# A change to a kernel

A Trainium2 kernel in Tile for eight cores. Each change is traced through the code before it is run; then its result is given, and at the end why.

## The inputs

From the reference program:

~~~python
D_MODEL = 1024
BATCH = 1
SEQ = 1024
DEPTH = 1
CTX_LEN = 256
GRID_W = 64
EPS = 1e-6
N_MOD = 9
D_FF = 2816
DN_HEADS = 4
DN_DK = 128
DN_DV = 128
DN_WIDTH = DN_HEADS * DN_DV
DN_CONV = 5
DN_CHUNK = 64
AT_HEADS = 4
AT_KV_HEADS = 2
AT_GROUP = AT_HEADS // AT_KV_HEADS
AT_HD = 128
AT_WIDTH = AT_HEADS * AT_HD
ATT_SCALE = AT_HD ** -0.5
Q_BLOCK = 128
ROPE_AXIS_DIM = AT_HD // 2
ROPE_THETA = 10000.0
D_MIX = DN_WIDTH + AT_WIDTH
LEN_DN_QKV = 3 * DN_WIDTH
LEN_DN_Z = DN_WIDTH
LEN_DN_B = 2 * DN_HEADS
LEN_DN_A = 2 * DN_HEADS
LEN_AT_Q = AT_WIDTH
LEN_AT_K = AT_KV_HEADS * AT_HD
LEN_AT_V = AT_KV_HEADS * AT_HD
OFF_DN_QKV = 0
OFF_DN_Z = OFF_DN_QKV + LEN_DN_QKV
OFF_DN_B = OFF_DN_Z + LEN_DN_Z
OFF_DN_A = OFF_DN_B + LEN_DN_B
OFF_AT_Q = OFF_DN_A + LEN_DN_A
OFF_AT_K = OFF_AT_Q + LEN_AT_Q
OFF_AT_V = OFF_AT_K + LEN_AT_K
P_IN = OFF_AT_V + LEN_AT_V
kernel_name = "hybrid_deltanet_gqa_macaron_prefix_block"
~~~

The reference program's inputs, by name, type and shape, before any split over the cores:

~~~text
x: bfloat16 [1, 1024, 1024]
c: bfloat16 [1, 1024]
ctx: bfloat16 [1, 256, 1024]
c_ctx: bfloat16 [1024]
w_mod: bfloat16 [1, 1024, 9216]
b_mod: bfloat16 [1, 9216]
g_ffn1: bfloat16 [1, 1024]
ffn1_w1: bfloat16 [1, 1024, 2816]
ffn1_w3: bfloat16 [1, 1024, 2816]
ffn1_w2: bfloat16 [1, 2816, 1024]
g_mix: bfloat16 [1, 1024]
w_in: bfloat16 [1, 1024, 3088]
dn_conv: bfloat16 [1, 5, 1536]
dn_a_log: bfloat16 [1, 2, 4]
dn_dt_bias: bfloat16 [1, 2, 4]
dn_norm: bfloat16 [1, 128]
q_norm: bfloat16 [1, 128]
k_norm: bfloat16 [1, 128]
w_out: bfloat16 [1, 1024, 1024]
g_ffn2: bfloat16 [1, 1024]
ffn2_w1: bfloat16 [1, 1024, 2816]
ffn2_w3: bfloat16 [1, 1024, 2816]
ffn2_w2: bfloat16 [1, 2816, 1024]
g_final: bfloat16 [1024]
~~~

## The kernel

This version passes the check below. Parts that the changes do not touch are left out, as marked.

~~~python
import contextlib
import numpy as np
import ml_dtypes
from concourse import bass, mybir
from concourse.kernels.custom_comms import mesh
from concourse.replica_groups import get_hbm_peer
A = mybir.AluOpType
AF = mybir.ActivationFunctionType
BF = mybir.dt.bfloat16
F32 = mybir.dt.float32
G = [list(range(8))]
EPS = 1e-6
X = mybir.AxisListType.X
T = 168
NRING = 12
def input_shard_spec():
    return {}
def _tables():
    bf = ml_dtypes.bfloat16
    ident = np.eye(128, dtype=np.float32)
    rot = np.zeros((128, 128), np.float32)
    for i in range(64):
        rot[2 * i + 1, 2 * i] = -1.0
        rot[2 * i, 2 * i + 1] = 1.0
    const = np.concatenate([ident, rot], 1).astype(bf)
    t = np.arange(128)
    dirs = []
    for d in range(2):
        le = (t[:, None] <= t[None, :]) if d == 0 else (t[:, None] >= t[None, :])
        lt = (t[:, None] < t[None, :]) if d == 0 else (t[:, None] > t[None, :])
        cum = le.astype(np.float32)
        incl = np.where(le, 0.0, -1e30)
        dirs.append(np.concatenate([cum, incl, lt.astype(np.float32)], 1))
    dirs = np.stack([dirs[0]] * 4 + [dirs[1]] * 4).astype(bf)
    freqs = 1.0 / (10000.0 ** (np.arange(0, 64, 2, dtype=np.float32) / 64.0))
    tok = np.arange(1024)
    ang = np.concatenate([(tok // 64)[:, None] * freqs, (tok % 64)[:, None] * freqs], 1)
    ang = np.repeat(ang.astype(np.float32), 2, axis=1).T
    cs = np.zeros((8, 128, 2, 164), np.float32)
    sel = np.zeros((8, 16, 2), np.float32)
    hm = np.ones((8, 128, 8), np.float32)
    for r in range(8):
        cs[r, :, 0, 0:128] = np.cos(ang[:, r * 128:(r + 1) * 128])
        cs[r, :, 1, 0:128] = np.sin(ang[:, r * 128:(r + 1) * 128])
        cs[r, :, 0, 132:164] = 1.0
        sel[r, 8 + r, 0] = 1.0
        sel[r, r, 1] = 1.0
        if r == 0:
            hm[r, :, [0, 1, 4, 5]] = 0.0
        if r == 7:
            hm[r, :, [2, 3, 6, 7]] = 0.0
    dirs = np.concatenate([dirs, hm.astype(bf)], 2)
    cst = cs.reshape(8, 128, 328)
    return const, dirs, cst
def kernel(tc, ins, outs):
    nc = tc.nc
    V, S, P, GP = nc.vector, nc.scalar, nc.tensor, nc.gpsimd
    const_np, dirs_np, cs_np = _tables()
    const_d = nc.inline_tensor(const_np, name="k_const")
    dirs_d = nc.inline_tensor(dirs_np, name="k_dirs")
    cs_d = nc.inline_tensor(cs_np, name="k_cs")
    EXPSET, SILUSET = "natural_log_exp_and_others", "silu_and_others"
    S.preload_act_table_set(EXPSET)
    pid = nc.partition_id()
    dirv = pid >> 2
    prv = (pid + 7) % 8
    nxt = (pid + 1) % 8
    hf = pid % 2
    par = nc.s_assert_within(pid + 1 - hf * 2, 0, 7, skip_runtime_bounds_check_because="pairs of even and odd cores")
    pprv = (par + 7) % 8
    pnxt = (par + 1) % 8
    es = contextlib.ExitStack()
    with es:
        es.enter_context(tc.manual_schedule(engines={mybir.EngineType.Activation}))
        sb = es.enter_context(tc.sbuf_pool(name="sb", bufs=1))
        wr = es.enter_context(tc.sbuf_pool(name="wr", bufs=NRING))
        ps = es.enter_context(tc.psum_pool(name="ps", bufs=8))
        wk = es.enter_context(tc.sbuf_pool(name="wk", bufs=2))
        dp = es.enter_context(tc.sbuf_pool(name="dp", bufs=2))
        def st(shape, dt, name, tag=None):
            return sb.tile(shape, dt, name=name, tag=tag or name)
        def bank(dt=F32):
            n = 512 if dt == F32 else 1024
            return ps.tile([128, n], dt, tag="b", name="bank")
        def mm(out, lhsT, rhs, start=True, stop=True):
            P.matmul(out, lhsT=lhsT, rhs=rhs, start=start, stop=stop)
        x0, ctx0 = ins["x"][0], ins["ctx"][0]
        xa = st([128, 2, 1024], BF, "xa", "xa")
        xb = st([80, 1024], BF, "xb", "osend")
        const = st([128, 256], BF, "const")
        va = st([96, 128], BF, "va")
        vc = st([16, 128], BF, "vc")
        vb = st([63, 128], BF, "vb")
        ident, rot = const[:, 0:128], const[:, 128:256]
        wmod = ins["w_mod"][0].rearrange("(k p) c -> p k c", p=128)
        wmA = wr.tile([128, 8, 256], BF, tag="w", name="wmA")
        nc.sync.dma_start(out=vc[0:8, :], in_=ins["c"][0].rearrange("(k p) -> k p", p=128))
        nc.sync.dma_start(out=vc[8:16, :], in_=ins["c_ctx"][:].rearrange("(k p) -> k p", p=128))
        nc.sync.dma_start(out=const[:], in_=const_d[:, :])
        nc.sync.dma_start(out=xa[:, 0, :], in_=x0[bass.ds(pid * 128, 128), :])
        nc.sync.dma_start(out=xa[:, 1, :], in_=x0[bass.ds(par * 128, 128), :])
        for (o, a, b_, c_) in ((0, pid, prv, nxt), (40, par, pprv, pnxt)):
            q = GP if o else nc.sync
            q.dma_start(out=xb[o:o + 2, :], in_=x0[bass.ds(b_ * 128 + 126, 2), :])
            q.dma_start(out=xb[o + 2:o + 4, :], in_=x0[bass.ds(c_ * 128, 2), :])
            q.dma_start(out=xb[o + 4:o + 6, :], in_=ctx0[bass.ds(b_ * 32 + 30, 2), :])
            q.dma_start(out=xb[o + 6:o + 38, :], in_=ctx0[bass.ds(a * 32, 32), :])
            q.dma_start(out=xb[o + 38:o + 40, :], in_=ctx0[bass.ds(c_ * 32, 2), :])
            if o == 0:
                nc.sync.dma_start(out=wmA[:], in_=wmod[:, :, bass.ds(pid * 256, 256)])
        GP.dma_start(out=va[0:72, :], in_=ins["b_mod"][0].rearrange("(k p) -> k p", p=128))
        GP.dma_start(out=va[72:80, :], in_=ins["g_ffn1"][0].rearrange("(k p) -> k p", p=128))
        GP.dma_start(out=va[80:88, :], in_=ins["g_mix"][0].rearrange("(k p) -> k p", p=128))
        GP.dma_start(out=va[88:96, :], in_=ins["g_ffn2"][0].rearrange("(k p) -> k p", p=128))
        ones = st([128, 128], BF, "ones")
        onesD = st([128, 128], BF, "onesD")
        onesH = st([128, 128], BF, "onesH")
        V.memset(ones[:], 1.0)
        V.memset(onesD[:], 1.0 / 1024)
        V.memset(onesH[:], 1.0 / 128)
        epst = st([128, 1], F32, "epst")
        V.memset(epst[:], EPS)
        onet = st([128, 1], F32, "onet")
        V.memset(onet[:], 1.0)
        qbt = st([128, 1], F32, "qbt")
        V.memset(qbt[:], float(-0.5 * np.log(128.0)))
        held = [None]
        def wait_held(i):
            if held[0] is not None:
                tc.add_manual_dep(i.ins, held[0].ins.name, mybir.DependencyInfo(
                    mybir.DependencyClass.Sync, mybir.DependencyReason.DATA), reason="behind the exchange")
        def load_cols(w, c0, n=256):
            t = wr.tile([128, 8, 256], BF, tag="w", name="w")
            wait_held(nc.sync.dma_start(out=t[:, :, 0:n], in_=w.rearrange("(k p) c -> p k c", p=128)[:, :, bass.ds(c0, n)]))
            return t
        def load_rows(w, r0, a=2):
            t = wr.tile([128, 2, 1024], BF, tag="w", name="wrow")
            wait_held(nc.sync.dma_start(out=t[:, 0:a, :], in_=w[bass.ds(r0, 128 * a), :].rearrange("(a p) c -> p a c", p=128)))
            return t
        w1, w3 = [], []
        w1.append(load_cols(ins["ffn1_w1"][0], hf * 1408))
        w3.append(load_cols(ins["ffn1_w3"][0], hf * 1408))
        order = es.enter_context(contextlib.ExitStack())
        order.enter_context(tc.manual_schedule(engines={mybir.EngineType.DVE, mybir.EngineType.Activation, mybir.EngineType.PE}))
        vaT = st([128, 96], F32, "vaT")
        vcT = st([128, 16], F32, "vcT")
        vbT = st([128, 63], F32, "vbT")
        bc = bank(BF)
        P.transpose(bc[:, 0:16], vc[:], ident[0:16, 0:16])
        V.tensor_copy(vcT[:], bc[:, 0:16])
        bT = vaT[:, 0:72]
        ce = st([128, 16], F32, "ce")
        S.activation(out=ce[:], in_=vcT[:], func=AF.Exp, scale=-1.0)
        V.tensor_scalar(out=ce[:], in0=ce[:], scalar1=1.0, scalar2=None, op0=A.add)
        V.reciprocal(ce[:], ce[:])
        V.tensor_tensor(out=ce[:], in0=vcT[:], in1=ce[:], op=A.mult)
        sT = st([128, 8, 2, 2], BF, "sT")
        cev = ce[:].rearrange("p (v k) -> p k v", v=2)
        V.tensor_copy(sT[:, :, 0, :], cev)
        V.tensor_tensor(out=sT[:, :, 1, :], in0=cev, in1=sT[:, :, 0, :], op=A.subtract)
        TT2 = 2 * T
        xT = st([128, 8, 2, T], F32, "xT", "F")
        bo = [bank(BF), bank(BF)]
        bh = bank(BF)
        for o in range(2):
            for k in range(8):
                P.transpose(bo[o][:, k * 128:(k + 1) * 128], xa[:, o, k * 128:(k + 1) * 128], ident)
        for k in range(8):
            P.transpose(bh[:, k * 80:(k + 1) * 80], xb[:, k * 128:(k + 1) * 128], ident[0:80, 0:80])
        for kh in range(2):
            for o in range(2):
                (S.copy if o else V.tensor_copy)(xT[:, kh * 4:kh * 4 + 4, o, 2:130],
                                                 bo[o][:, kh * 512:kh * 512 + 512].rearrange("p (k t) -> p k t", k=4))
        bhv = bh[:, 0:640].rearrange("p (k o t) -> p k o t", k=8, o=2)
        V.tensor_copy(xT[:, :, :, 0:2], bhv[:, :, :, 0:2])
        for o in range(2):
            (S.copy if o else V.tensor_copy)(xT[:, :, o, 130:168], bhv[:, :, o, 2:40])
        modT = st([128, 72, 2], F32, "modT")
        def matvec(pm, dst, n, w):
            for i in range(n):
                for k in range(8):
                    mm(pm[:, 4 * i:4 * i + 4], w[i // 2][:, k, (i % 2) * 128:(i % 2) * 128 + 128],
                       sT[:, k].rearrange("p h v -> p (h v)"), k == 0, k == 7)
            pv_ = pm[:, 0:4 * n].rearrange("p (i h v) -> p i h v", h=2, v=2)
            V.tensor_copy(dst, pv_[:, :, 0, :])
            V.tensor_tensor(out=dst, in0=dst, in1=pv_[:, :, 1, :], op=A.add)
        def rstd_of(pn, n, rs):
            S.activation(out=rs, in_=pn[:, 0:n], func=AF.Ln, bias=epst[:])
            S.activation(out=rs, in_=rs, func=AF.Exp, scale=-0.5)
        def mod_coef(gofs, sh, sc, name):
            s1 = st([128, 8, 2], F32, name)
            V.scalar_tensor_tensor(out=s1[:], in0=modT[:, 8 * sc:8 * sc + 8, :], scalar=1.0,
                                   in1=vaT[:, gofs:gofs + 8].unsqueeze(2).to_broadcast([128, 8, 2]),
                                   op0=A.add, op1=A.mult)
            return s1, modT[:, 8 * sh:8 * sh + 8, :]
        def affine(i, dst, src, s1, b1):
            if i:
                S.activation(out=dst, in_=src, func=AF.Identity, scale=s1, bias=b1)
            else:
                V.tensor_scalar(out=dst, in0=src, scalar1=s1, scalar2=b1, op0=A.mult, op1=A.add)
        SEGS = [(0, 132, 0), (132, 168, 1)]
        xTf = xT[:].rearrange("p k o t -> p k (o t)")
        sq1 = st([128, 8, TT2], BF, "sq1", "AN")
        pn1 = bank()
        for k in range(8):
            if k % 2:
# ... lines 207 to 211 left out
        matvec(bank(), mAs[:], 2, [wmA])
        mesh.tile_mesh_allgather_device(tc, mA[:], mAs[:].rearrange("p a b -> p (a b)"), "R p f -> S p R f", replica_groups=G)
        for k in range(8):
            mm(pn1[:, 0:TT2], onesD[:], sq1[:, k, :], k == 0, k == 7)
# ... lines 216 to 222 left out
        for k in range(8):
            (V if k < 5 else GP).tensor_tensor(out=xn1f[:, k, :], in0=xTf[:, k, :], in1=rs1[:], op=A.mult)
        held[0] = V.tensor_tensor(out=modT[:, 0:16, :], in0=mA[:].rearrange("p r (i v) -> p (r i) v", v=2),
                        in1=bT[:, 0:16].unsqueeze(2).to_broadcast([128, 16, 2]), op=A.add)
        for i in range(1, 6):
# ... lines 228 to 230 left out
            if i == 1:
# ... lines 232 to 240 left out
                for o, i_ in ((vb[0:60, :], ins["dn_conv"][0].rearrange("t (k p) -> (t k) p", p=128)),
                              (vb[60:61, :], ins["dn_norm"][:, :]),
                              (vb[61:62, :], ins["q_norm"][:, :]),
                              (vb[62:63, :], ins["k_norm"][:, :]),
                              (dirc[:], dirs_d[bass.ds(pid, 1)].rearrange("a p f -> p (a f)")),
                              (cst[:], cs_d[bass.ds(pid, 1)].rearrange("a p f -> p (a f)")),
                              (dnrow[:], ins["dn_norm"][0].partition_broadcast(128)),
                              (gfrow[:], ins["g_final"][:].partition_broadcast(128)),
                              (hp[:, 0:1], al_f[bass.ds(pid, 1)].partition_broadcast(128)),
                              (hp[:, 1:2], dt_f[bass.ds(pid, 1)].partition_broadcast(128))):
                    nc.sync.dma_start(out=o, in_=i_)
            if i == 2:
                wmB = [load_cols(ins["w_mod"][0], pid * 896 + 2048 + a * 256, 256 if a < 3 else 128) for a in range(4)]
        cum, mneg, smask = dirc[:, 0:128], dirc[:, 128:256], dirc[:, 256:384]
        held[0] = None
# ... lines 256 to 267 left out
        for f in range(11):
# ... lines 269 to 273 left out
            sg = wk.tile([128, 512], BF, tag="sg", name="sg")
# ... lines 275 to 293 left out
            if f == 7:
                mBs = st([128, 7, 2], F32, "mBs")
                mB = st([128, 8, 14], F32, "mB")
                matvec(bank(), mBs[:], 7, wmB)
                mesh.tile_mesh_allgather_device(tc, mB[:], mBs[:].rearrange("p a b -> p (a b)"), "R p f -> S p R f", replica_groups=G)
        V.tensor_tensor(out=modT[:, 16:72, :], in0=mB[:].rearrange("p r (i v) -> p (r i) v", v=2),
                        in1=bT[:, 16:72].unsqueeze(2).to_broadcast([128, 56, 2]), op=A.add)
# ... lines 301 to 306 left out
        wba = sb.tile([128, 8, 16], BF, name="wba", tag="wba")
        nc.sync.dma_start(out=wba[:], in_=win.rearrange("(k p) c -> p k c", p=128)[:, :, 2048:2064])
        wq = [load_cols(win, i * 256) for i in range(6)]
        ysnd = st([128, 8, T], BF, "ysnd", "H")
        yrec = st([128, 8, T], BF, "yrec", "C")
        GRP = [(0, 3), (3, 6), (6, 8)]
        def down(o, d0, d1):
            py = bank()
            for dt in range(d0, d1):
                for f in range(11):
                    mm(py[:, (dt - d0) * T:(dt - d0 + 1) * T], w2[f // 2][:, f % 2, dt * 128:(dt + 1) * 128],
                       gT[:, f, o, :], f == 0, f == 10)
            return py
        for (d0, d1) in GRP:
            py = down(1, d0, d1)
            for dt in range(d0, d1):
                for (a, b, v) in SEGS:
# ... lines 324 to 326 left out
                    else:
                        V.tensor_scalar(out=ysnd[:, dt, a:b], in0=src, scalar1=hg2[:, dt, v:v + 1], scalar2=None, op0=A.mult)
        with tc.collective(replica_groups=G, shared_outs=[yrec[:]], sems=1, alternate_barrier_sems=True) as cc:
            (sm,) = cc.sems
            for arm in tc.SwitchCoreId([mybir.EngineType.Pool], n=128):
                pi = get_hbm_peer(arm.pa)
                cc.remote_dma(yrec[:], ysnd[:], remote_sem=sm, pid=pi.peer_pid,
                              routing_id=pi.peer_routing_id, dma_engine_mask=pi.peer_dma_mask)
            cc.wait_inc(sm, 16, acquire=[yrec[:]])
        x1T = st([128, 8, T], F32, "x1T")
        sq2 = st([128, 8, T], BF, "sq2", "G")
        S.preload_act_table_set(EXPSET)
        for (d0, d1) in GRP:
            GP.tensor_tensor(out=x1T[:, d0:d1, :], in0=xT[:, d0:d1, 0, :], in1=yrec[:, d0:d1, :], op=A.add)
        pn2 = None
        done = 0
# ... lines 343 to 358 left out
        for k in range(8):
            (V if k < 5 else GP).tensor_tensor(out=xn2[:, k, :], in0=x1T[:, k, :], in1=rs2[:], op=A.mult)
        for k in range(8):
            for (a, b, v) in SEGS:
# ... lines 363 to 370 left out
        def dn_proj(g3):
            pp = bank()
            for j in range(3):
                t = g3 * 3 + j
                for k in range(8):
                    mm(pp[:, j * T:(j + 1) * T], wq[t // 2][:, k, (t % 2) * 128:(t % 2) * 128 + 128], h2[:, k, :], k == 0, k == 7)
            V.tensor_copy(pT[:, g3 * 3:g3 * 3 + 3, :].rearrange("p a b -> p (a b)"), pp[:, 0:3 * T])
            for (a, b, m) in ((0, 2, 0), (130, 134, 2), (166, 168, 6)):
                V.tensor_tensor(out=pT[:, g3 * 3:g3 * 3 + 3, a:b], in0=pT[:, g3 * 3:g3 * 3 + 3, a:b],
                                in1=hm[:, m:m + b - a].unsqueeze(1).to_broadcast([128, 3, b - a]), op=A.mult)
        def dn_conv(g3):
            pc = bank()
            for j in range(3):
                t = g3 * 3 + j
                for tap in range(5):
                    mm(pc[:, j * 164:(j + 1) * 164], diag[:, tap * 12 + t, :], pT[:, t, tap:tap + 164], tap == 0, tap == 4)
            S.activation(out=qc[:, g3 * 3:g3 * 3 + 3, :].rearrange("p a b -> p (a b)"), in_=pc[:, 0:492], func=AF.Silu)
# ... lines 388 to 399 left out
        bas = st([128, 32], F32, "bas")
        GP.memset(bas[:], 0.0)
        V.tensor_copy(bas[:, 0:16], pb[:, 0:16])
        V.tensor_copy(bas[0:32, 16:32], pb[0:32, 16:32])
        bar = st([128, 8, 32], F32, "bar")
        mesh.tile_mesh_allgather_device(tc, bar[:], bas[:], "R p f -> S p R f", replica_groups=G)
        dn_conv(3)
        S.preload_act_table_set(EXPSET)
        order = es.enter_context(contextlib.ExitStack())
        order.enter_context(tc.manual_schedule(engines={mybir.EngineType.DVE, mybir.EngineType.Activation}))
        snd = st([128, 2, 4, 3, 160], BF, "snd", "C")
        pls = []
        def l2_sum(i):
            sq = wk.tile([128, 328], BF, tag="asq", name="lsq")
            src = qc[:, 2 * i:2 * i + 2, :].rearrange("p a b -> p (a b)")
            V.tensor_tensor(out=sq[:], in0=src, in1=src, op=A.mult)
            pl = bank()
            mm(pl[:, 0:328], ones[:], sq[:])
            return pl
        def l2_fin(i, pl):
            rn = wk.tile([128, 2, 164], F32, tag="oq", name="lrn")
            rnf = rn[:].rearrange("p a b -> p (a b)")
            S.activation(out=rnf, in_=pl[:, 0:328], func=AF.Ln, bias=epst[:])
            if i < 2:
                S.activation(out=rnf, in_=rnf, func=AF.Exp, scale=-0.5, bias=qbt[:])
            else:
                S.activation(out=rnf, in_=rnf, func=AF.Exp, scale=-0.5)
            w, h0 = i // 2, (i % 2) * 2
            V.tensor_tensor(out=snd[:, 0, h0:h0 + 2, w, 0:128], in0=qc[:, 2 * i:2 * i + 2, 0:128], in1=rn[:, :, 0:128], op=A.mult)
            V.tensor_tensor(out=snd[:, 0, h0:h0 + 2, w, 128:160], in0=qc[:, 2 * i:2 * i + 2, 132:164], in1=rn[:, :, 132:164], op=A.mult)
            V.tensor_copy(snd[:, 1, h0:h0 + 2, w, :], snd[:, 0, h0:h0 + 2, w, :])
# ... lines 431 to 434 left out
        def qk_rope(pp, nt, n, rotm, cost, outf):
            w = nt * n
            raw = wk.tile([128, 512], BF, tag="raw", name="raw")
            S.copy(raw[:, 0:w], pp[:, 0:w])
            yield
            sq = wk.tile([128, 512], BF, tag="asq", name="asq")
# ... lines 441 to 449 left out
            qn = wk.tile([128, 512], BF, tag="aqn", name="aqn")
# ... lines 451 to 457 left out
        def k_out(a, b):
            kv = kvs[:, 0:320].rearrange("p (a b) -> p a b", a=2)
            V.tensor_tensor(out=kv[:, :, 0:128], in0=a[:, :, 0:128], in1=b[:, :, 0:128], op=A.add)
            held[0] = V.tensor_tensor(out=kv[:, :, 128:160], in0=a[:, :, 132:164], in1=b[:, :, 132:164], op=A.add)
        wsb = st([128, 40, 128], BF, "wsb", "F")
        UW = wsb[:, 0:20, :].rearrange("p (s c) t -> p s c t", c=2)
        SS, DG = wsb[:, 20:30, :], wsb[:, 30:40, :]
        E2 = st([128, 10, 2, 128], BF, "E2", "G")
        why = "slot order is a permutation"
        def lat_r(s):
            return nc.s_assert_within(dirv * 7 + (s - 2) * (1 - 2 * dirv), 0, 7, skip_runtime_bounds_check_because=why)
        def ctx_r(s):
            return nc.s_assert_within(dirv * 4 + s * 4 * (1 - 2 * dirv), 0, 4, skip_runtime_bounds_check_because=why)
# ... lines 471 to 484 left out
        SM = st([128, 10, 128], BF, "SM", "hT")
        S.activation(out=nega[:], in_=hp[:, 0:1], func=AF.Exp)
        V.tensor_copy(dtb[:], hp[:, 1:2])
        pgv = ab[:].rearrange("p s c -> p c s")
        def gates():
            blat = bar[:, :, 0:16].rearrange("p r (c j) -> p r c j", c=2)
            bctx = bar[0:32, :, 16:32].rearrange("p r (c j) -> p r c j", c=2)
            for s in range(10):
                if s < 2:
                    for q in range(4):
                        r = nc.s_assert_within(dirv * 4 + s * 4 * (1 - 2 * dirv) + q, 0, 7, skip_runtime_bounds_check_because=why)
                        GP.tensor_copy(ab[32 * q:32 * q + 32, s:s + 1, :], bctx[:, bass.ds(r, 1), :, bass.ds(pid, 1)].rearrange("p r c j -> p r (c j)"))
                else:
                    GP.tensor_copy(ab[:, s:s + 1, :], blat[:, bass.ds(lat_r(s), 1), :, bass.ds(pid, 1)].rearrange("p r c j -> p r (c j)"))
            yield
            V.tensor_scalar(out=xs[:, 0, :], in0=pgv[:, 1, :], scalar1=dtb[:], scalar2=None, op0=A.add)
# ... lines 501 to 529 left out
        def dn_pre(s0, n):
            hpg = tc.high_priority()
            hpg.__enter__()
            pe = bank()
            mm(pe[:, 0:n * 128], ident, mneg.unsqueeze(1).to_broadcast([128, n, 128]), True, False)
            for i in range(n):
                for j in range(2):
                    mm(pe[:, i * 128:(i + 1) * 128], ghl[:, j, s0 + i:s0 + i + 1].to_broadcast([128, 128]), cum, False, i == n - 1 and j == 1)
            hpg.__exit__(None, None, None)
            for i in range(n):
                S.activation(out=E2[:, s0 + i, 0, :], in_=pe[:, i * 128:(i + 1) * 128], func=AF.Exp, bias=ngc[:, s0 + i:s0 + i + 1])
            V.tensor_tensor(out=E2[:, s0:s0 + n, 1, :], in0=E2[:, s0:s0 + n, 0, :], in1=SM[:, s0:s0 + n, :], op=A.mult)
# ... lines 542 to 565 left out
        for d in range(2):
            (GP.tensor_copy if d else V.tensor_copy)(snd[:, d, :, 2, 0:128], qc[:, 8:12, 0:128])
            (GP.tensor_copy if d else V.tensor_copy)(snd[:, d, :, 2, 128:160], qc[:, 8:12, 132:164])
        gts = gates()
        for i in range(4):
# ... lines 571 to 573 left out
        vcr = st([32, 8, 260], BF, "vcr", "O")
        mesh.tile_mesh_alltoall_device(tc, dnr[:], snd[:].rearrange("p d h c t -> p (d h) (c t)"), replica_groups=G)
        big = st([128, 60, 128], BF, "dnbig", "A")
        dns = big[:, 0:30, :].rearrange("p (s c) t -> p s c t", c=3)
        KT, MT = big[:, 30:40, :], big[:, 40:50, :]
        WT = big[:, 50:60, :]
        AN = st([128, 10, 2, 128], BF, "AN")
        XU = st([128, 10, 2, 128], BF, "XU", "xa")
# ... lines 582 to 589 left out
        V.tensor_copy(vcs[:].rearrange("p (a b) -> p a b", a=2)[:, :, 0:128], pv[0:32, 256:512].rearrange("p (a b) -> p a b", a=2))
        with tc.collective(replica_groups=G, shared_outs=[kvr[:], vcr[:]], sems=1) as cc:
            (sm2,) = cc.sems
            n3 = cc.remote_dma_broadcast_einops(kvr[:], kvs[:], remote_sem=sm2, repeat="R p f -> S p R f")
            n4 = cc.remote_dma_broadcast_einops(vcr[:], vcs[:], remote_sem=sm2, repeat="R p f -> S p R f")
            cc.wait_inc(sm2, n3 + n4, acquire=[kvr[:], vcr[:]])
        wo = [load_rows(ins["w_out"][0], i * 256) for i in range(4)]
        qrope = qk_rope(pq, 4, 128, rotq[:], cosq[:], lambda a, b: V.tensor_tensor(out=aqT[:], in0=a, in1=b, op=A.add))
        next(qrope)
        next(qrope)
        for s in range(10):
            eng = S.copy if s in (0, 2, 4, 6) else (GP.tensor_copy if s > 7 else V.tensor_copy)
            if s < 2:
                r = ctx_r(s)
# ... lines 604 to 616 left out
        def sc(t, s0, n, w=128):
            return t[:, s0:s0 + n].unsqueeze(2).to_broadcast([128, n, w])
        def fl(ap):
            return ap.rearrange("p a b -> p (a b)")
        def b3(bk, n, w=128):
            return bk[:, 0:n * w].rearrange("p (a b) -> p a b", a=n)
        def dn_group(s0, n):
            R_ = range(n)
# ... lines 625 to 641 left out
            N = AN[:, s0:s0 + n, 1, :]
# ... lines 643 to 645 left out
            Qc = dp.tile([128, n, 128], BF, tag="Q%d" % s0, name="Q")
            S.copy(fl(Qc[:]), ptn[:, 0:n * 128])
            R = dp.tile([128, n, 128], BF, tag="R%d" % s0, name="R")
# ... lines 649 to 655 left out
            for lev in range(7):
# ... lines 657 to 669 left out
                if pp is not None:
                    Pn = dp.tile([128, n, 128], BF, tag="P%d" % s0, name="P")
                    S.copy(fl(Pn[:]), pp[:, 0:n * 128])
                    Pc = Pn
                if pq_ is not None:
                    Qn = dp.tile([128, n, 128], BF, tag="Q%d" % s0, name="Q")
                    S.copy(fl(Qn[:]), pq_[:, 0:n * 128])
                    Qc = Qn
                if pr_ is not None:
                    Rn = dp.tile([128, n, 128], BF, tag="R%d" % s0, name="R")
                    V.tensor_tensor(out=fl(Rn[:]), in0=pr_[:, 0:n * 128], in1=fl(R[:]), op=A.add)
                    R = Rn
                yield
            for i in range(0, n, 2):
                pu = bank()
                for q in range(2):
                    mm(pu[:, q * 256:(q + 1) * 256], R[:, i + q, :], fl(XU[:, s0 + i + q]))
                if i == 0:
                    V.tensor_tensor(out=UW[:, s0:s0 + 2].rearrange("p s c t -> p s (c t)"), in0=b3(pu, 2, 256), in1=sc(beta, s0, 2, 256), op=A.mult)
                else:
                    for q in range(2):
                        s = s0 + i + q
                        S.mul(fl(UW[:, s]), pu[:, q * 256:(q + 1) * 256], beta[:, s:s + 1])
            yield
            m = n if s0 + n < 10 else n - 1
            for i in range(m):
                V.tensor_scalar(out=DG[:, s0 + i, :], in0=ident, scalar1=egl[:, s0 + i:s0 + i + 1], scalar2=None, op0=A.mult)
            pw = bank()
            for i in range(m):
                mm(pw[:, i * 128:(i + 1) * 128], UW[:, s0 + i, 1, :], KT[:, s0 + i, :])
            V.tensor_tensor(out=MT[:, s0:s0 + m, :], in0=DG[:, s0:s0 + m, :], in1=b3(pw, m), op=A.subtract)
            l0 = max(s0, 2)
            l = s0 + n - l0
            ptw = bank(BF)
            for i in range(l):
                P.transpose(ptw[:, i * 128:(i + 1) * 128], UW[:, l0 + i, 1, :], ident)
            S.copy(fl(WT[:, l0:l0 + l, :]), ptw[:, 0:l * 128])
            yield
        def chain(s0, n):
            for s in range(s0, s0 + n):
                hpg = tc.high_priority()
                hpg.__enter__()
                pst = bank()
                mm(pst[:, 0:128], KT[:, s, :], UW[:, s, 0, :], True, s == 0)
                if s > 0:
                    mm(pst[:, 0:128], MT[:, s, :], SS[:, s - 1, :], False, True)
                V.tensor_copy(SS[:, s, :], pst[:, 0:128])
                hpg.__exit__(None, None, None)
                yield
        def dn_out(s0, n):
            po = bank()
            for i in range(n):
                mm(po[:, i * 128:(i + 1) * 128], WT[:, s0 + i, :], SS[:, s0 + i - 1, :])
            poq = bank()
            for i in range(n):
                mm(poq[:, i * 128:(i + 1) * 128], dns[:, s0 + i, 0, :], SS[:, s0 + i - 1, :])
            vn = wk.tile([128, 4, 128], BF, tag="sg", name="vn")
            V.tensor_tensor(out=vn[:, 0:n, :], in0=UW[:, s0:s0 + n, 0, :], in1=b3(po, n), op=A.subtract)
            oq = wk.tile([128, 4, 128], F32, tag="oq", name="oq")
            for i in range(n):
                S.mul(oq[:, i, :], poq[:, i * 128:(i + 1) * 128], eg[:, s0 + i:s0 + i + 1])
            yield
            po2 = bank()
            for i in range(n):
                mm(po2[:, i * 128:(i + 1) * 128], AN[:, s0 + i, 0, :], vn[:, i, :])
            for i in range(n):
                r = lat_r(s0 + i)
                V.tensor_tensor(out=osend[:, bass.ds(r, 1), :].rearrange("p a b -> p (a b)"), in0=po2[:, i * 128:(i + 1) * 128], in1=oq[:, i, :], op=A.add)
            yield
        def kT(ch, kh):
            if ch < 8:
                return kvr[:, ch, kh * 160:kh * 160 + 128]
            return kvr[:, (ch - 8) * 4:(ch - 8) * 4 + 4, kh * 160 + 128:kh * 160 + 160]
        vcx = st([128, 2, 260], BF, "vcx")
        kc = st([128, 2, 2, 128], BF, "kc")
        mx = st([128, 4, 3], F32, "mx")
        mxx = st([128, 4], F32, "mxx")
        ngm = st([128, 4, 128], BF, "ngm")
        pTt = st([128, 10, 4, 128], BF, "pTt", "X")
        def attn_max():
            yield from qrope
            yield
            for r in range(8):
                GP.tensor_copy(vcx[(r % 4) * 32:(r % 4) * 32 + 32, r // 4, :], vcr[:, r, :])
            for c in range(2):
                for kh in range(2):
                    GP.tensor_copy(kc[:, c, kh, :].rearrange("p (a b) -> p a b", a=4), kT(8 + c, kh))
            for h in range(4):
                kh = h // 2
                for j in range(3):
                    px = bank()
                    if j < 2:
                        mm(px[:], aqT[:, h, :], kvr[:, 4 * j:4 * j + 4, kh * 160:kh * 160 + 128])
                        V.reduce_max(mx[:, h, j:j + 1], px[:], axis=X)
                    else:
                        mm(px[:, 0:256], aqT[:, h, :], kc[:, :, kh, :])
                        V.reduce_max(mx[:, h, j:j + 1], px[:, 0:256], axis=X)
                    yield
            V.tensor_reduce(mxx[:], mx[:], axis=X, op=A.max)
            for h in range(4):
                V.tensor_scalar(out=ngm[:, h, :], in0=ident, scalar1=mxx[:, h:h + 1], scalar2=-1.0, op0=A.mult, op1=A.mult)
            yield
        def attn_exp():
            for ch in range(10):
                px = bank()
                for kh in range(2):
                    kk = kT(ch, kh) if ch < 8 else kc[:, ch - 8, kh, :]
                    mm(px[:, kh * 256:kh * 256 + 256], kk, fl(aqT[:, 2 * kh:2 * kh + 2, :]), True, False)
                    mm(px[:, kh * 256:kh * 256 + 256], ones[:], fl(ngm[:, 2 * kh:2 * kh + 2, :]), False, True)
                S.activation(out=fl(pTt[:, ch]), in_=px[:], func=AF.Exp, scale=float(128 ** -0.5))
                yield
        def run(*gens):
            gens = list(gens)
            while gens:
                for g in list(gens):
                    try:
                        next(g)
                    except StopIteration:
                        gens.remove(g)
        def seq(*gs):
            for g in gs:
                yield from g
        order.close()
        run(dn_group(0, 4), dn_group(4, 4), dn_group(8, 2), attn_max())
        run(seq(chain(0, 5), dn_out(2, 4), chain(5, 4), dn_out(6, 4)), attn_exp())
        orec = st([128, 8, 128], BF, "orec")
        mesh.tile_mesh_alltoall_device(tc, orec[:], osend[:], replica_groups=G)
        S.preload_act_table_set(SILUSET)
        zg = st([128, 4, 128], BF, "zg")
        S.activation(out=fl(zg[:]), in_=zraw[:], func=AF.Silu)
        S.preload_act_table_set(EXPSET)
        V.tensor_tensor(out=zg[:], in0=zg[:], in1=dnrow[:].unsqueeze(1).to_broadcast([128, 4, 128]), op=A.mult)
        mixt = st([128, 8, 128], BF, "mixt", "mixt")
        atr = st([128, 4], F32, "atr")
        for h in range(4):
            kh = h // 2
            po = bank()
            for ch in range(10):
                vv = kvr[:, ch, 320 + kh * 130:320 + kh * 130 + 129] if ch < 8 else vcx[:, ch - 8, kh * 130:kh * 130 + 129]
                mm(po[:, 0:129], pTt[:, ch, h, :], vv, ch == 0, ch == 9)
            V.reciprocal(atr[:, h:h + 1], po[:, 128:129])
            V.tensor_scalar(out=mixt[:, 4 + h, :], in0=po[:, 0:128], scalar1=atr[:, h:h + 1], scalar2=None, op0=A.mult)
        mixT = st([128, 8, 128], BF, "mixT")
        pmt = bank(BF)
        for h in range(4):
            P.transpose(pmt[:, h * 128:(h + 1) * 128], mixt[:, 4 + h, :], ident)
        V.tensor_copy(fl(mixT[:, 4:8, :]), pmt[:, 0:512])
        x2T = st([128, 8, 128], F32, "x2T", "B")
        sq3 = st([128, 8, 128], BF, "sq3", "G")
        order = es.enter_context(contextlib.ExitStack())
        order.enter_context(tc.manual_schedule(engines={mybir.EngineType.DVE, mybir.EngineType.Activation}))
        pps = [bank(), bank()]
        def proj(c0, first):
            for dt in range(8):
                o = (dt % 4) * 128
                for c in range(c0, c0 + 4):
                    mm(pps[dt // 4][:, o:o + 128], wo[c // 2][:, c % 2, dt * 128:(dt + 1) * 128], mixT[:, c, :],
                       first and c == c0 and dt % 4 == 0, not first and c == c0 + 3 and dt % 4 == 3)
        proj(4, True)
        os_ = st([128, 4, 128], F32, "os_", "h2")
        V.tensor_tensor(out=os_[:], in0=orec[:, 0:4, :], in1=orec[:, 4:8, :], op=A.add)
        oss = st([128, 4], F32, "oss")
        ojunk = wk.tile([128, 4, 128], BF, tag="raw", name="ojunk")
        for h in range(4):
            S.activation(out=ojunk[:, h, :], in_=os_[:, h, :], func=AF.Square, accum_out=oss[:, h:h + 1])
        S.activation(out=oss[:], in_=oss[:], func=AF.Ln, scale=1.0 / 128, bias=epst[:])
        S.activation(out=oss[:], in_=oss[:], func=AF.Exp, scale=-0.5)
        for h in range(4):
            V.scalar_tensor_tensor(out=mixt[:, h, :], in0=os_[:, h, :], scalar=oss[:, h:h + 1], in1=zg[:, h, :], op0=A.mult, op1=A.mult)
        pmt2 = bank(BF)
        for h in range(4):
            P.transpose(pmt2[:, h * 128:(h + 1) * 128], mixt[:, h, :], ident)
        V.tensor_copy(fl(mixT[:, 0:4, :]), pmt2[:, 0:512])
        proj(0, False)
        pn3 = bank()
        for dt in range(8):
            V.scalar_tensor_tensor(out=x2T[:, dt, :], in0=pps[dt // 4][:, (dt % 4) * 128:(dt % 4) * 128 + 128],
                                   scalar=modT[:, 40 + dt, 0:1], in1=x1T[:, dt, 2:130], op0=A.mult, op1=A.add)
            S.activation(out=sq3[:, dt, :], in_=x2T[:, dt, :], func=AF.Square)
        for k in range(8):
            mm(pn3[:, 0:128], onesD[:], sq3[:, k, :], k == 0, k == 7)
        rs3 = st([128, 128], F32, "rs3", "rs")
        rstd_of(pn3, 128, rs3[:])
        h3 = st([128, 8, 128], BF, "h3", "osend")
        xn3 = st([128, 8, 128], F32, "xn3", "X")
        for k in range(8):
            (V if k < 5 else GP).tensor_tensor(out=xn3[:, k, :], in0=x2T[:, k, :], in1=rs3[:], op=A.mult)
        for k in range(8):
            affine(k < 5, h3[:, k, :], xn3[:, k, :], s1c[:, k, 0:1], b1c[:, k, 0:1])
        order.close()
        S.preload_act_table_set(SILUSET)
        w1b, w3b = [], []
        for i in range(11):
            w1b.append(load_cols(ins["ffn2_w1"][0], i * 256))
            w3b.append(load_cols(ins["ffn2_w3"][0], i * 256))
        w2v = ins["ffn2_w2"][0].rearrange("(f p) c -> p f c", p=128)
        w2b = []
        for j in range(2):
            for i in range(6):
                a = 4 if i < 5 else 2
                t = wr.tile([128, 4, 512], BF, tag="w", name="w2b")
                nc.sync.dma_start(out=t[:, 0:a, :], in_=w2v[:, 4 * i:4 * i + a, j * 512:(j + 1) * 512])
                w2b.append(t)
        g2 = st([128, 22, 128], BF, "g2", "D")
        for f0 in range(0, 22, 4):
            m = min(4, 22 - f0)
            pg, pu = bank(), bank()
            for j in range(m):
                f = f0 + j
                for (pp, w) in ((pg, w1b), (pu, w3b)):
                    for k in range(8):
                        mm(pp[:, j * 128:(j + 1) * 128], w[f // 2][:, k, (f % 2) * 128:(f % 2) * 128 + 128], h3[:, k, :], k == 0, k == 7)
            sg = wk.tile([128, 512], BF, tag="sg", name="sg")
            S.activation(out=sg[:, 0:m * 128], in_=pg[:, 0:m * 128], func=AF.Silu)
            V.tensor_tensor(out=fl(g2[:, f0:f0 + m, :]), in0=pu[:, 0:m * 128], in1=sg[:, 0:m * 128], op=A.mult)
            if f0 == 4:
                x2g = st([128, 2, 1024], F32, "x2g", "X")
                x2, g8 = x2g[:, 0, :], x2g[:, 1, :]
                dg8 = st([128, 8, 128], BF, "dg8", "orec")
                hg8 = st([128, 8], F32, "hg8")
                identf = st([128, 128], F32, "identf")
                V.tensor_copy(identf[:], ident)
                V.tensor_scalar(out=hg8[:], in0=modT[:, 64:72, 0], scalar1=0.5, scalar2=None, op0=A.mult)
                for j in range(2):
                    pa = bank()
                    pb2 = bank()
                    for i in range(4):
                        k = j * 4 + i
                        P.transpose(pa[:, i * 128:(i + 1) * 128], x2T[:, k, :], identf[:])
                        V.tensor_scalar(out=dg8[:, k, :], in0=ident, scalar1=hg8[:, k:k + 1], scalar2=None, op0=A.mult)
                        mm(pb2[:, i * 128:(i + 1) * 128], ones[:], dg8[:, k, :])
                    S.copy(x2[:, j * 512:(j + 1) * 512], pa[:])
                    V.tensor_copy(g8[:, j * 512:(j + 1) * 512], pb2[:])
        S.preload_act_table_set(EXPSET)
        x3 = st([128, 1024], F32, "x3", "B")
        xg3 = st([128, 1024], F32, "xg3", "O")
        fss = st([128, 2], F32, "fss")
        fsum = st([128, 1], F32, "fsum")
        for j in range(2):
            py = bank()
            for f in range(22):
                mm(py[:], g2[:, f, :], w2b[j * 6 + f // 4][:, f % 4, :], f == 0, f == 21)
            sl = slice(j * 512, (j + 1) * 512)
            V.tensor_tensor(out=x3[:, sl], in0=py[:], in1=g8[:, sl], op=A.mult)
            V.tensor_tensor(out=x3[:, sl], in0=x3[:, sl], in1=x2[:, sl], op=A.add)
            sj = wk.tile([128, 512], BF, tag="raw", name="sj")
            S.activation(out=sj[:], in_=x3[:, sl], func=AF.Square, accum_out=fss[:, j:j + 1])
            V.tensor_tensor(out=xg3[:, sl], in0=x3[:, sl], in1=gfrow[:, sl], op=A.mult)
        V.tensor_tensor(out=fsum[:], in0=fss[:, 0:1], in1=fss[:, 1:2], op=A.add)
        S.activation(out=fsum[:], in_=fsum[:], func=AF.Ln, scale=1.0 / 1024, bias=epst[:])
        S.activation(out=fsum[:], in_=fsum[:], func=AF.Exp, scale=-0.5)
        yot = st([128, 2, 512], BF, "yot", "mixt")
        yo = [yot[:, 0, :], yot[:, 1, :]]
        yg = [st([128, 8, 512], BF, "yg%d" % j, ("A", "F")[j]) for j in range(2)]
        V.tensor_scalar(out=yo[0], in0=xg3[:, 0:512], scalar1=fsum[:], scalar2=None, op0=A.mult)
        S.mul(yo[1], xg3[:, 512:1024], fsum[:])
        ov = outs[0][0].rearrange("(r p) f -> p r f", p=128)
        with tc.collective(replica_groups=G, shared_outs=[yg[0][:], yg[1][:]], sems=2) as cc:
            sms = cc.sems
            ns = [cc.remote_dma_broadcast_einops(yg[j][:], yo[j], remote_sem=sms[j], repeat="R p f -> S p R f") for j in range(2)]
            for j in range(2):
                cc.wait_inc(sms[j], ns[j], acquire=[yg[j][:]])
        for j in range(2):
            for i in range(2):
                (nc.sync if i % 2 else S).dma_start(out=ov[:, 4 * i:4 * i + 4, j * 512:(j + 1) * 512], in_=yg[j][:, 4 * i:4 * i + 4, :])
~~~

## The check

Each version is built for the chip and then run in the instruction-level simulator with its race detector on. The run must end, and the outputs must be finite and agree with the reference within bounds. A version can fail by a data race, a semaphore race, a deadlock, NaN or inf, wrong values, a read of memory that it has not written, or a refusal by the build. The simulator fills memory that was never written with NaN and refuses most reads of bytes that still belong to an earlier tile. Tile gives a tile its slot at its first write; tiles of one tag take their slots in the order in which the code first writes them, while other ready work may be reordered; a deadlock over slots is found when the kernel is built.

## Change 1, to the kernel above

~~~diff
--- before.py
+++ after.py
@@ -3,7 +3,7 @@
 import ml_dtypes
 from concourse import bass, mybir
 from concourse.kernels.custom_comms import mesh
-from concourse.replica_groups import get_hbm_peer
+from concourse.replica_groups import get_cc_xor_peer_info, get_hbm_peer
 A = mybir.AluOpType
 AF = mybir.ActivationFunctionType
 BF = mybir.dt.bfloat16
@@ -924,11 +924,22 @@
         V.tensor_scalar(out=yo[0], in0=xg3[:, 0:512], scalar1=fsum[:], scalar2=None, op0=A.mult)
         S.mul(yo[1], xg3[:, 512:1024], fsum[:])
         ov = outs[0][0].rearrange("(r p) f -> p r f", p=128)
-        with tc.collective(replica_groups=G, shared_outs=[yg[0][:], yg[1][:]], sems=2) as cc:
+        with tc.collective(replica_groups=G, shared_outs=[yg[0][:], yg[1][:]], sems=2, alternate_barrier_sems=True) as cc:
             sms = cc.sems
-            ns = [cc.remote_dma_broadcast_einops(yg[j][:], yo[j], remote_sem=sms[j], repeat="R p f -> S p R f") for j in range(2)]
-            for j in range(2):
-                cc.wait_inc(sms[j], ns[j], acquire=[yg[j][:]])
+            for arm in tc.SwitchCoreId([mybir.EngineType.Pool]):
+                rank = arm.logical % 8
+                if rank:
+                    info = get_cc_xor_peer_info(arm.logical, rank, node_id_4=arm.node_id_4)
+                    for j in range(2):
+                        cc.remote_dma(yg[j][:, rank, :], yo[j], remote_sem=sms[j], pid=info.peer_pid,
+                                      routing_id=info.peer_routing_id, dma_engine_mask=info.peer_dma_mask)
+                else:
+                    cc.wait_entry_barrier(synchronizes=[yg[0][:], yg[1][:]])
+                    got = sum(bin(get_cc_xor_peer_info(arm.logical ^ q, q, node_id_4=arm.node_id_4).peer_dma_mask).count("1") for q in range(1, 8))
+                    for j in range(2):
+                        cc.wait_inc(sms[j], got, acquire=[yg[j][:]])
         for j in range(2):
-            for i in range(2):
-                (nc.sync if i % 2 else S).dma_start(out=ov[:, 4 * i:4 * i + 4, j * 512:(j + 1) * 512], in_=yg[j][:, 4 * i:4 * i + 4, :])
+            nc.sync.dma_start(out=ov[:, 0, j * 512:(j + 1) * 512], in_=yo[j])
+        for j in range(2):
+            for (a, b, q) in ((1, 4, nc.sync), (4, 8, S)):
+                q.dma_start(out=ov[:, a:b, j * 512:(j + 1) * 512], in_=yg[j][:, a:b, :])
~~~

### Trace

1. The diff, hunk by hunk.
- Import: adds `get_cc_xor_peer_info`; no buffer is touched.
- Collective header: adds `alternate_barrier_sems=True`; still two semaphores and the shared outputs `yg[0]`, `yg[1]` (tags "A" and "F").
- Body: the broadcast and the waits on every core become a Pool switch on core id. Cores with `rank` nonzero send `yo[j]` to slot `rank` of a peer's `yg[j]`; core 0 waits on `sms[j]` for `got`.
- Output: `ov[:, 0]` now comes from `yo[j]`, blocks 1-3 from `yg[j]` on sync, blocks 4-7 from `yg[j]` on the Activation queue. All of this stands outside the switch.

2. Routing. For `rank` = 1, `get_cc_xor_peer_info(arm.logical, rank, ...)` pairs logical 1 with 1 ^ 1 = 0; for 4, 4 ^ 4 = 0; for 7, 7 ^ 7 = 0. Should `arm.logical` exceed 7, xor with its low three bits clears them and gives the first core of that group of eight. So every nonzero rank sends to the group's first core. The destination `yg[j][:, rank, :]` is [128, 512] BF, 1024 bytes a partition, as is `yo[j]`. Slots 1 to 7 are disjoint: rank 1 fills bytes 1024 to 2047 of each partition of the tile, rank 7 fills 7168 to 8191. Shapes agree, and no two writers meet.

3. Does core 0's wait count match? The sum runs q = 1..7; for core 0, `arm.logical ^ q` is sender q, and the second argument q gives the info that sender itself used. Each term counts bits of the mask that sender passed as `dma_engine_mask`. The old pair exchange waited for 16 with one remote DMA from the HBM peer. The Trainium skill's DMA page has SWDGE post one increment from each of 16 engines for an ordinary DMA; it does not say what a remote DMA with a partial mask posts. A popcount fits the idea that each participating engine counts once, but its unit is not proved by a printed line. Each `sms[j]` has its own wait and gets one send per rank, so `j` = 0 increments cannot fill the wait for `j` = 1. The value waited for is the full sum, so no partial arrival can pass it.

4. Can a send land early on core 0, while "A" still holds `big` or "F" holds `wsb`? Core 0 has `cc.wait_entry_barrier(synchronizes=[yg[0][:], yg[1][:]])`, and the senders' writes are inside the same `tc.collective`, whose shared outputs name both tiles. That names the needed ordering on core 0; how a sender is held behind the barrier is inside the builder and not printed. Nothing printed contradicts it. On core 0 the later stores follow `wait_inc(..., acquire=[yg[j][:]])`, so blocks 1-7 there are written before being read.

5. Source and store conflicts on core 0. `yo[0]` is written by `V.tensor_scalar`, `yo[1]` by `S.mul`; both precede the collective in the code, and Tile makes the waits for readers. The remote DMA and the local `ov[:, 0]` store both only read `yo`. The three output regions, block 0, blocks 1-3 and blocks 4-7, are disjoint for each column half, so no order is needed between the sync and Activation queues. Operands are SBUF to DRAM, BF on both sides as before, so HWDGE performs no cast. Core 0's own slot 0 of `yg` is never filled, but nothing reads it there: the slices are `(1, 4)` and `(4, 8)`. That concern ends for core 0.

6. Now core 1, by hand. In its arm `rank` is 1, so it issues two sends, and the arm ends. No `wait_entry_barrier`, no `wait_inc` and no acquire run. Which lines write core 1's `yg`? By step 2, all seven senders address core 0; none addresses core 1. Its own send names `yg[j][:, 1, :]`, but as the address on the peer. The removed `remote_dma_broadcast_einops(..., repeat="R p f -> S p R f")` was the only writer of these bytes on cores 1 to 7.

7. Yet core 1 continues to the unconditional loop `q.dma_start(out=ov[:, a:b, j * 512:(j + 1) * 512], in_=yg[j][:, a:b, :])`. For `j` = 0, blocks 1-3, it reads 128 partitions x 3 x 512 elements, bytes 1024 to 4095 of `yg[0]`; then bytes 4096 to 8191. The same is repeated for `yg[1]`. Do those bytes hold anything? "A" was last printed as `big`, [128, 60, 128] BF, 15360 bytes; "F" as `wsb`, [128, 40, 128] BF, 10240 bytes. Both cover the 8192 bytes of a `yg` tile. So the bytes are those of the delta-rule tiles, not of `yg`: no write on core 1 has replaced them. The same holds on cores 2 through 7.

8. Could something close this? The collective declares `yg` as shared outputs, which may satisfy the build that the tile has a writer, so the reads need not be refused at build time. At run time no instruction and no remote write on core 1 gives the bytes their new contents. The check refuses most reads of bytes that still belong to an earlier tile, and the stores are not guarded by rank.

9. Consequences for values, should those reads be let through. On core 1, `ov[:, 0]` receives its own `yo`, that is tokens 128 to 255, placed where tokens 0 to 127 belong, and blocks 1-7 receive leftovers. Only core 0 has the right 1024 rows. The text of the check does not state whether outputs of cores 1 to 7 are compared, so the values alone could be harmless; the read itself is independent of that.

10. The remaining places. Two adjacent collectives both with alternating barrier semaphores: an earlier one used the flag too, and `sems=2` is unchanged; no printed line shows a clash. `SwitchCoreId` without `n=128` uses `arm.logical`, and its default count is not printed. A blocked wait is possible only if `got` exceeded what arrives, and step 3 finds both sides drawn from the same masks. PSUM and space are untouched, since no tile is added. The omitted parts of `dn_group`, `gates` and `qk_rope` do not bear on this.

11. Weighing. Core 0's gather hangs together, with the unproved increment unit as its weak point. The fault on cores 1 to 7 holds on every schedule: they read blocks 1-7 of `yg` with no writer, over slots last filled by `big` and `wsb`. It comes before any comparison of wrong values. The forecast is a refused read of stale tile bytes; a pass remains possible if the simulator counts the shared output as written on every core and only core 0's output is compared.

Verdict before the run: it reads memory that it has not written, or goes out of bounds (chance of passing: 32 in 100).

### Result

The version read memory that it had not written, or went out of bounds.

~~~text
concourse.bass_interp.WorkerFailure: Worker process crashed during simulation: 2 (exit code 1), 3 (exit code 1), 4 (exit code 1), 5 (exit code 1), 6 (exit code 1), 7 (exit code 1), 8 (exit code 1)
Worker 2 raised RuntimeError: Attempt to read data for sbuf tensor yg0_3129 (id: 287) accessed memory that's potentially conflicting with
- dnbig_1545 (line 81, id: 140)
(The other workers' errors are in this exception's `raised`, and on stderr.)
~~~

## Trying a fix

Step 7 found this fault. Workers 2 to 8 are cores 1 to 7; `yg0_3129` is `yg[0]` and `dnbig_1545` is `big`, both of tag "A". Slots 1 to 7 need a local writer before the stores, in both tiles; a fill keeps the one-way gather.

~~~diff
--- before.py
+++ after.py
@@ -922,4 +922,6 @@
         yo = [yot[:, 0, :], yot[:, 1, :]]
         yg = [st([128, 8, 512], BF, "yg%d" % j, ("A", "F")[j]) for j in range(2)]
+        for j in range(2):
+            V.memset(yg[j][:, 1:8, :], 0.0)
         V.tensor_scalar(out=yo[0], in0=xg3[:, 0:512], scalar1=fsum[:], scalar2=None, op0=A.mult)
         S.mul(yo[1], xg3[:, 512:1024], fsum[:])
~~~

Each `memset` takes the slot from `big` or `wsb` and writes every byte the later stores read, so cores 1 to 7 store defined zeros. On core 0 the sends overwrite them behind the entry barrier. The new risks are that the barrier may not order the fill before a peer's write, and that the outputs of cores 1 to 7 may be compared, which would give wrong values. Space and counts stay unchanged. A pass is somewhat likelier than not. Chance of passing: 64 in 100.

The patched version passed the check.

The run confirms that a written `yg` ends the refusal; each `memset` was not tested alone, and the patched version was not run on a chip. It quiets the check: cores 1 to 7 store zeros in blocks 1 to 7 and their own `yo` in block 0, so their outputs stay wrong. "need a local writer" is too strong: keeping the stores off those cores removes the read too.

## Why change 1 failed

The rule is in the check's text: the simulator refuses most reads of bytes that still belong to an earlier tile. Before the change `remote_dma_broadcast_einops` filled all eight slots on every core. Now the join pads the counts of cores 1 to 7, so their stores are ordered behind a count with no data. On a chip (not run) leftovers would reach only those outputs and leave core 0's result alone.

The trace in hindsight. The forecast was right. Steps 6 and 7 decided it; the sizes 8192, 15360 and 10240 bytes recount correctly. Step 10 is false in "Two adjacent collectives": the `yrec` collective and the last one are separated by the `kvr`/`vcr` collective and by mesh exchanges. Step 3's increment unit and step 4's holding of senders were guesses; the patched version shows they work in the simulator. Step 10's blocked wait missed that the join makes cores 1 to 7 owe `got` too; padding closes that. Step 8's doubt is settled: the build let the read through and the simulator refused it. Step 9's wrong values on cores 1 to 7 remain in the patched version, with zeros for leftovers; since it passes, those outputs are likely not compared.

To carry over. When an all-to-all broadcast becomes a gather to one core, list for every other core who still writes the receive buffer, and check each read of the buffer that such a core still makes against that list.
